# A change to a kernel

A Trainium2 kernel in Tile. Each change is traced through the code before it is run; then its result is given, and at the end why.

## The inputs

From the reference program:

~~~python
D_MODEL = 2048
BATCH = 1
SEQ = 512
DEPTH = 1
CHUNK = 64
D_MIX = D_MODEL
D_HGRN = D_MIX // 2
HGRN_HEAD_DIM = 128
HGRN_HEADS = D_HGRN // HGRN_HEAD_DIM
D_SSM = D_MIX - D_HGRN
SSM_HEAD_DIM = 64
SSM_HEADS = D_SSM // SSM_HEAD_DIM
SSM_GROUPS = 4
SSM_HPG = SSM_HEADS // SSM_GROUPS
SSM_STATE = 128
SSM_CONV = 4
SSM_CONV_DIM = D_SSM + 2 * SSM_GROUPS * SSM_STATE
D_IN_PROJ = 4 * D_HGRN + D_SSM + SSM_CONV_DIM + SSM_HEADS
D_FF = 5632
FFN_CONV = 3
N_MOD = 6
EPS = 1e-6
DT_MIN = 1e-3
DT_MAX = 1e-1
A_MIN = 1.0
A_MAX = 16.0
kernel_name = 'hybrid_hgrn2_ssd_convffn_adaln'
_first_inputs = setup_inputs
_narrow_inputs = setup_inputs
~~~

The reference program's inputs, by name, type and shape:

~~~text
x: float32 [1, 512, 2048]
c: float32 [1, 2048]
w_mod: float32 [1, 2048, 12288]
b_mod: float32 [1, 12288]
norm1_w: float32 [1, 2048]
w_in: float32 [1, 2048, 7184]
hgrn_lb: float32 [2, 1024]
hgrn_gnorm_w: float32 [1, 1024]
ssd_conv_w: float32 [1, 4, 2048]
ssd_conv_b: float32 [1, 2048]
ssd_dt_bias: float32 [1, 16]
ssd_a_log: float32 [1, 16]
ssd_d: float32 [1, 16]
ssd_norm_w: float32 [1, 1024]
w_out: float32 [1, 2048, 2048]
norm2_w: float32 [1, 2048]
ffn_w_up: float32 [1, 2048, 11264]
ffn_conv_w: float32 [1, 3, 11264]
ffn_conv_b: float32 [1, 11264]
ffn_w_down: float32 [1, 5632, 2048]
final_norm_w: float32 [2048]
~~~

## The kernel

This version passes the check below. Parts that the changes do not touch are left out, as marked.

~~~python
from contextlib import ExitStack
import concourse.bass as bass
from concourse import mybir
from concourse._compat import with_exitstack
from concourse.masks import make_identity
F32 = mybir.dt.float32
F32R = mybir.dt.float32r
I8 = mybir.dt.int8
AF = mybir.ActivationFunctionType
ALU = mybir.AluOpType
PSUM = bass.MemoryType.PSUM
P = 128
S = 512
NT = S // P
D = 2048
KT = D // P
DH = 1024
HEADS = 8
GROUPS = 4
HPG = 4
HD = 64
DFF = 5632
NF = DFF // P
EPS = 1e-6
C_Q, C_F, C_V, C_G, C_Z, C_X, C_B, C_C, C_DT = 0, 1024, 2048, 3072, 4096, 5120, 6144, 6656, 7168
SEGMENTS = ((0, 0, 2), (1, 0, 2), (2, 0, 4), (1, 2, 6), (0, 2, 8), (2, 4, 10), (1, 6, 12), (None, 0, 16),
            (2, 10, 16), (0, 8, 16), (1, 12, 16))
LEVELS = (1, 2, 4, 8, 16, 32, 64)
@with_exitstack
def hybrid_block_kernel(
    ctx: ExitStack,
    tc,
    x, c, w_mod, b_mod, norm1_w, w_in, hgrn_lb, hgrn_gnorm_w, ssd_conv_w, ssd_conv_b,
    ssd_dt_bias, ssd_a_log, ssd_d, ssd_norm_w, w_out, norm2_w, ffn_w_up, ffn_conv_w,
    ffn_conv_b, ffn_w_down, final_norm_w, out,
):
    nc = tc.nc
    xd = x.rearrange("b s d -> (b s) d")
    outd = out.rearrange("b s d -> (b s) d")
    wmod, win, wout, wup, wdn = w_mod[0], w_in[0], w_out[0], ffn_w_up[0], ffn_w_down[0]
    cst = ctx.enter_context(tc.tile_pool(name="cst", bufs=1))
    big = ctx.enter_context(tc.tile_pool(name="big", bufs=15))
    wst = ctx.enter_context(tc.tile_pool(name="wst", bufs=5))
    modp = ctx.enter_context(tc.tile_pool(name="modp", bufs=2))
    tmp = ctx.enter_context(tc.tile_pool(name="tmp", bufs=9))
    sml = ctx.enter_context(tc.tile_pool(name="sml", bufs=3))
    psa = ctx.enter_context(tc.tile_pool(name="psa", bufs=6, space=PSUM))
    psm = ctx.enter_context(tc.tile_pool(name="psm", bufs=2, space=PSUM))
    uid = [0]
    def nm(s):
        uid[0] += 1
        return f"{s}_{uid[0]}"
    def E(dtype=F32, name="e", tag="e"):
        return big.tile([P, 2048], dtype, tag=tag, name=nm(name), bufs={"e": 13, "y": 2, "a": 2}[tag])
    def T(name="t", dtype=F32):
        return tmp.tile([P, 512], dtype, tag="t", name=nm(name))
    def ACC(name="acc"):
        return psa.tile([P, 512], F32, tag="acc", name=nm(name))
    def MIS(name="mis"):
        return psm.tile([P, 512], F32, tag="mis", name=nm(name))
    def SM(cols, name="s"):
        return sml.tile([P, cols], F32, tag=f"s{cols}", name=nm(name))
    def CT(shape, name, dtype=F32):
        return cst.tile(shape, dtype, tag=name, name=name)
    V, A, G, PE = nc.vector, nc.scalar, nc.gpsimd, nc.tensor
    def bc(ap, shape):
        return ap.unsqueeze(len(ap.shape)).broadcast_to(shape)
    ident = CT([P, P], "ident")
    make_identity(nc, ident)
    ones = CT([P, P], "ones")
    V.memset(ones, 1.0)
    tri = CT([P, P], "tri")
    G.affine_select(out=tri, in_=ones, pattern=[[1, P]], base=0, channel_multiplier=-1,
                    compare_op=ALU.is_ge, fill=0.0)
    tri64 = CT([P, P], "tri64")
    V.tensor_copy(out=tri64, in_=tri)
    V.memset(tri64[0:64, 64:128], 0.0)
    suf = CT([P, P], "suf")
# ... lines 79 to 82 left out
    V.tensor_copy(out=l1m[0:64, 0:64], in_=suf[0:64, 0:64])
    V.tensor_scalar(out=l1m[64:128, 64:128], in0=tri[64:128, 64:128], scalar1=-1.0, scalar2=None, op0=ALU.mult)
    expo = CT([P, 32], "expo")
    V.memset(expo, -0.5)
    def vec_rows(parts, name, q=nc.gpsimd):
        rows = T(name + "r")
        r = 0
        for ap, k in parts:
            q.dma_start(out=rows[r:r + k, 0:P], in_=ap)
            r += k
        return rows, r, name
    def vec_t(rows, n, name):
        ps = MIS()
        PE.transpose(out=ps[:, 0:n], in_=rows[0:n, 0:P], identity=ident[0:n, 0:n])
        t = CT([P, n], name)
        V.tensor_copy(out=t, in_=ps[:, 0:n])
        return t
    def r1(ap):
        return ap.rearrange("o (r p) -> (o r) p", p=P)
    def r2(ap):
        return ap.rearrange("o w (r p) -> (o w r) p", p=P)
    rows_c = vec_rows([(r1(c), KT)], "cT", nc.sync)
    cT = vec_t(*rows_c)
    csig = SM(KT)
    A.activation(out=csig, in_=cT, func=AF.Sigmoid)
    V.tensor_tensor(out=cT, in0=cT, in1=csig, op=ALU.mult)
    def wchunk(dram, k0, nk, pieces):
        raw = wst.tile([P, 2, 512], F32, tag="raw", name=nm("raw"))
        hi = wst.tile([P, 2, 512], F32R, tag="hi", name=nm("whi"), bufs=2)
        lo = wst.tile([P, 2, 512], F32R, tag="lo", name=nm("wlo"), bufs=2)
        o = w = 0
        parts = []
        for c0, n in pieces:
            nc.sync.dma_start(
                out=raw[:, 0:nk, o:o + n],
                in_=dram[k0 * P:(k0 + nk) * P, c0:c0 + n].rearrange("(k p) n -> p k n", p=P))
            if n < P:
                shp = [P, nk, HD // n, n]
                parts.append((hi[:, 0:nk, o:o + HD].rearrange("p k (r n) -> p k r n", n=n),
                              hi[:, 0:nk, o + HD:o + P].rearrange("p k (r n) -> p k r n", n=n),
                              raw[:, 0:nk, o:o + n].unsqueeze(2).broadcast_to(shp)))
            else:
                w = o + n
            o += n
        if w:
            parts.insert(0, (hi[:, 0:nk, 0:w], lo[:, 0:nk, 0:w], raw[:, 0:nk, 0:w]))
        with tc.high_priority(offset=600):
            for h_, l_, r_ in parts:
                A.copy(out=h_, in_=r_)
                V.tensor_tensor(out=l_, in0=r_, in1=h_.bitcast(F32), op=ALU.subtract)
        return hi, lo
    def mm3(ps, lh, ll, rh, rl, first, last):
        PE.matmul(out=ps, lhsT=lh, rhs=rh, start=first, stop=False)
        PE.matmul(out=ps, lhsT=lh, rhs=rl, start=False, stop=False)
        PE.matmul(out=ps, lhsT=ll, rhs=rh, start=False, stop=last)
    modT = CT([P, 64], "modT")
    MCOL = {0: 0, 1: 16, 3: 32, 4: 48}
    def mod_unit(part, j4):
        acc = modp.tile([P, 512], F32, tag="macc", name=nm("macc"))
        c0 = part * D + j4 * 512
        for q in range(8):
            m = wst.tile([P, 2, 512], F32, tag="raw", name=nm("m"))
            nc.sync.dma_start(out=m, in_=wmod[q * 256:(q + 1) * 256, c0:c0 + 512].rearrange("(k p) n -> p k n", p=P))
            for k in range(2):
                kt = 2 * q + k
                if kt == 0:
                    V.tensor_scalar(out=acc, in0=m[:, k, :], scalar1=cT[:, kt:kt + 1], scalar2=None, op0=ALU.mult)
                else:
                    V.scalar_tensor_tensor(out=acc, in0=m[:, k, :], scalar=cT[:, kt:kt + 1], in1=acc,
                                           op0=ALU.mult, op1=ALU.add)
            if q < 7:
                yield
        ps = MIS()
        if part in (2, 5):
            PE.matmul(out=ps, lhsT=ones, rhs=acc, start=True, stop=True)
            g = gates[part][:, j4 * 512:(j4 + 1) * 512]
            V.tensor_tensor(out=g, in0=g, in1=ps, op=ALU.add)
        else:
            for i in range(4):
                PE.matmul(out=ps[:, i:i + 1], lhsT=acc[:, i * P:(i + 1) * P], rhs=ones[:, 0:1], start=True, stop=True)
            k = 4 * j4
            o = MCOL[part] + k
            V.tensor_tensor(out=modT[:, o:o + 4], in0=ps[:, 0:4], in1=bT[:, part * 16 + k:part * 16 + k + 4],
                            op=ALU.add)
            if part == 4:
                V.scalar_tensor_tensor(out=modT[:, o:o + 4], in0=modT[:, o:o + 4], scalar=1.0, in1=n2T[:, k:k + 4],
                                       op0=ALU.add, op1=ALU.mult)
        yield
    bg = []
    rate, credit = [0], [0]
    def tick(n=None):
        credit[0] += rate[0] if n is None else n
        while credit[0] >= 1:
            credit[0] -= 1
            while bg:
                if next(bg[0], "end") == "end":
                    bg.pop(0)
                else:
                    break
    def mod_pair(j2):
        acc = modp.tile([P, 512], F32, tag="macc", name=nm("macc"))
        for q in range(8):
            m = wst.tile([P, 2, 512], F32, tag="raw", name=nm("m"))
# ... lines 186 to 208 left out
    gates = {}
    def gate_tile(part):
        g = E(name="gate", tag="a")
        nc.scalar.dma_start(out=g, in_=b_mod[0, part * D:(part + 1) * D].partition_broadcast(P))
        gates[part] = g
    def rstd_of(ssq, n, width):
        ms = SM(n, "ms")
        V.tensor_scalar(out=ms, in0=ssq, scalar1=1.0 / width, scalar2=EPS, op0=ALU.mult, op1=ALU.add)
        r = SM(n, "rstd")
        G.tensor_tensor(out=r, in0=ms, in1=expo[:, 0:n], op=ALU.pow)
        return r
    def rstd_bcast(rs):
        ps = MIS()
        for t in range(NT):
            PE.matmul(out=ps[:, t * P:(t + 1) * P], lhsT=rs[:, t:t + 1].broadcast_to([P, P]), rhs=ident,
                      start=True, stop=True)
        return ps
    def transposed_one(src, dst, k0, t, evac, ps, n=4):
        for j in range(n):
            PE.transpose(out=ps[:, j * P:(j + 1) * P], in_=src[:, (k0 + j) * P:(k0 + j + 1) * P], identity=ident)
        o = dst.rearrange("p (j s) -> p j s", j=4)[:, k0 % 4:k0 % 4 + n, t * P:(t + 1) * P]
        i = ps[:, 0:n * P].rearrange("p (j s) -> p j s", j=n)
        if evac % 2:
            A.copy(out=o, in_=i)
        else:
            V.tensor_copy(out=o, in_=i)
    def modulate(src, kt, rb, a, sh, hi, lo):
        t = T("hm")
        V.scalar_tensor_tensor(out=t, in0=src, scalar=a, in1=rb, op0=ALU.mult, op1=ALU.mult)
        A.activation(out=hi, in_=t, func=AF.Identity, bias=sh)
        V.scalar_tensor_tensor(out=lo, in0=t, scalar=sh, in1=hi.bitcast(F32), op0=ALU.add, op1=ALU.subtract)
    xs_ = [E(name="x") for _ in range(NT)]
    xT = [E(name="xT", tag="a" if q == 3 else "e") for q in range(4)]
    def x_load(t):
        nc.sync.dma_start(out=xs_[t], in_=xd[t * P:(t + 1) * P, :])
    xr = {}
    def x_rstd(t):
        ssq = SM(1, "ssq")
        A.activation(out=xbc[t].rearrange("p b s -> p (b s)"), in_=xs_[t], func=AF.Square, accum_out=ssq)
        ms = SM(1, "ms")
        xr[t] = r = SM(1, "rstd")
        A.activation(out=ms, in_=ssq, func=AF.Copy, scale=1.0 / D, bias=EPS)
        G.tensor_tensor(out=r, in0=ms, in1=expo[:, 0:1], op=ALU.pow)
    def x_norm(t):
        A.activation(out=xs_[t], in_=xs_[t], func=AF.Copy, scale=xr[t])
        for q in range(4):
            transposed_one(xs_[t], xT[q], 4 * q, t, q < 3, ACC())
    hhi = [None] * KT
    hlo = [None] * KT
    htiles = {}
    def h_slot(kt):
        q, j = divmod(kt, 4)
        if j == 0:
            htiles[q] = (E(F32R, "hhi"), E(F32R, "hlo"))
        hi, lo = htiles[q]
        hhi[kt], hlo[kt] = hi[:, j * 512:(j + 1) * 512], lo[:, j * 512:(j + 1) * 512]
    def make_h1(kt):
        h_slot(kt)
        src = xT[kt // 4][:, (kt % 4) * 512:(kt % 4 + 1) * 512]
        t = T("hm")
        A.activation(out=t, in_=src, func=AF.Identity, scale=modT[:, 16 + kt:17 + kt], bias=modT[:, kt:kt + 1])
        A.copy(out=hhi[kt], in_=t)
        V.tensor_tensor(out=hlo[kt], in0=t, in1=hhi[kt].bitcast(F32), op=ALU.subtract)
    def make_h2(kt, src, rb):
        h_slot(kt)
        modulate(src, kt, rb, modT[:, 48 + kt:49 + kt], modT[:, 32 + kt:33 + kt], hhi[kt], hlo[kt])
    ytile = []
    def yv(t):
        return ytile[t // 2].rearrange("p (t f) -> p t f", t=2)[:, t % 2, :]
    xbc = {}
    def ssd_block(ps, g, which):
        ch = {0: 2 * g, 1: 2 * g + 1, 2: 8 + g, 3: 12 + g}[which]
        y = T("cy")
        A.activation(out=y, in_=ps, func=AF.Identity, scale=cwT[:, 48 + ch:49 + ch], bias=cbT[:, ch:ch + 1])
        for k in (1, 2, 3):
            V.scalar_tensor_tensor(out=y[:, k:], in0=ps[:, :S - k], scalar=cwT[:, (3 - k) * 16 + ch:(3 - k) * 16 + ch + 1],
                                   in1=y[:, k:], op0=ALU.mult, op1=ALU.add)
        A.activation(out=xbc[g][:, which, :], in_=y, func=AF.Silu)
    drm = ctx.enter_context(tc.tile_pool(name="drm", bufs=1, space=bass.MemoryType.DRAM))
    acrow = drm.tile([64, P], F32, tag="acrow", name="acrow")
# ... lines 289 to 291 left out
    e3 = CT([P, 3, 64], "e3")
    def ssd_dt(src):
        pt = MIS()
        for t in range(NT):
            PE.transpose(out=pt[:, t * P:(t + 1) * P], in_=src[:, t * P:(t + 1) * P], identity=ident)
        xb, e, z, z2, p = (T(s_)[:, 0:64] for s_ in ("xb", "en", "zz", "z2", "pp"))
        def c4(t_):
            return t_.rearrange("p (c h) -> p c h", c=4)
        V.tensor_tensor(out=c4(xb), in0=c4(pt)[:, :, 0:16], in1=dtb.unsqueeze(1).broadcast_to([P, 4, 16]), op=ALU.add)
        V.tensor_tensor(out=c4(xb), in0=c4(pt)[:, :, 64:80], in1=c4(xb), op=ALU.add)
        V.scalar_tensor_tensor(out=e, in0=xb, scalar=-1.0, in1=xb, op0=ALU.mult, op1=ALU.min)
        A.activation(out=e, in_=e, func=AF.Exp)
        V.tensor_scalar(out=z, in0=e, scalar1=2.0, scalar2=None, op0=ALU.add)
        V.reciprocal(out=z, in_=z)
        V.tensor_tensor(out=z, in0=z, in1=e, op=ALU.mult)
        V.tensor_tensor(out=z2, in0=z, in1=z, op=ALU.mult)
        V.tensor_scalar(out=p, in0=z2, scalar1=1.0 / 19, scalar2=None, op0=ALU.mult)
        for k in (17, 15, 13, 11, 9, 7, 5, 3):
            V.scalar_tensor_tensor(out=p, in0=p, scalar=1.0 / k, in1=z2, op0=ALU.add, op1=ALU.mult)
        V.scalar_tensor_tensor(out=p, in0=p, scalar=1.0, in1=z, op0=ALU.add, op1=ALU.mult)
        V.tensor_scalar(out=xb, in0=xb, scalar1=0.0, scalar2=None, op0=ALU.max)
        V.scalar_tensor_tensor(out=dtt, in0=p, scalar=2.0, in1=xb, op0=ALU.mult, op1=ALU.add)
        V.tensor_tensor(out=c4(dta), in0=c4(dtt), in1=an.unsqueeze(1).broadcast_to([P, 4, 16]), op=ALU.mult)
        pc = MIS()
        for i, m in enumerate((tri, suf, ones, tri64, l1m)):
            PE.matmul(out=pc[:, i * 64:(i + 1) * 64], lhsT=m, rhs=dta, start=True, stop=True)
        A.activation(out=e3.rearrange("p a b -> p (a b)"), in_=pc[:, 0:192], func=AF.Exp)
        V.tensor_scalar(out=negb[:, :, :, 0].rearrange("p h c -> p c h"),
                        in0=pc[:, 192:256].rearrange("p (c h) -> p c h", h=16),
                        scalar1=-1.0, scalar2=None, op0=ALU.mult)
        V.tensor_copy(out=negb[:, :, :, 1].rearrange("p h c -> p c h"),
                      in_=pc[:, 256:320].rearrange("p (c h) -> p c h", h=16))
        pr = MIS()
        PE.matmul(out=pr[0:64, 0:P], lhsT=dta, rhs=tri64, start=True, stop=True)
        ar = T("acr")
        V.tensor_copy(out=ar[0:64, 0:P], in_=pr[0:64, 0:P])
        nc.gpsimd.dma_start(out=acrow, in_=ar[0:64, 0:P])
    def ssd_mix(g):
# ... lines 330 to 333 left out
        dt3 = dtt.rearrange("p (c h) -> p c h", h=16)
        hs = slice(4 * g, 4 * g + 4)
        if not ytile:
            ytile.extend([E(name="y", tag="y"), E(name="y", tag="y")])
        ea = E(name="xdt", tag="a")
        xdt = ea[:, 0:1024].rearrange("p (c f) -> p c f", c=4)
        xdec = ea[:, 1024:2048].rearrange("p (c f) -> p c f", c=4)
        def ycols(cp):
            return ytile[cp].rearrange("p (t f) -> p t f", t=2)[:, :, g * 256:(g + 1) * 256]
        def h4(ap):
            return ap.rearrange("p c (h f) -> p c h f", h=4)
        ps = MIS()
        for t in range(NT):
            PE.matmul(out=ps[:, t * P:(t + 1) * P], lhsT=xb[:, 2, t * P:(t + 1) * P],
                      rhs=xb[:, 3, t * P:(t + 1) * P], start=True, stop=True)
            yield 0
        cbm = T("cbm")
        V.tensor_tensor(out=cbm.rearrange("p (c t) -> p c t", c=4), in0=ps.rearrange("p (c t) -> p c t", c=4),
                        in1=tri.unsqueeze(1).broadcast_to([P, 4, P]), op=ALU.mult)
        mt = {}
        def decay(h):
            hh = 4 * g + h
            m = mt[h] = T("mm")
            nc.gpsimd.dma_start(out=m.rearrange("p (c t) -> p c t", c=4),
                                in_=acrow.rearrange("(c h) t -> h c t", h=16)[hh].partition_broadcast(P))
            m8 = m.rearrange("p (a t) -> p a t", a=8)
            V.tensor_tensor(out=m8, in0=m8, in1=bc(negb[:, hh, :, :].rearrange("p c b -> p (c b)"), [P, 8, 64]),
                            op=ALU.add)
            V.tensor_scalar(out=m, in0=m, scalar1=0.0, scalar2=None, op0=ALU.min)
            A.activation(out=m, in_=m, func=AF.Exp)
            V.tensor_tensor(out=m, in0=m, in1=cbm, op=ALU.mult)
        decay(0)
        for cp in range(2):
            ps = MIS()
            for cc in range(2):
                for b in range(2):
                    t = 2 * cp + cc
                    PE.transpose(out=ps[:, cc * 256 + b * P:cc * 256 + (b + 1) * P], in_=xb[:, b, t * P:(t + 1) * P],
                                 identity=ident)
                    yield 0
            xv = ps.rearrange("p (c h f) -> p c h f", c=2, h=4)
            shp = [P, 2, 4, HD]
            c2 = slice(2 * cp, 2 * cp + 2)
            V.tensor_tensor(out=h4(xdt[:, c2, :]), in0=xv, in1=bc(dt3[:, c2, hs], shp), op=ALU.mult)
            V.tensor_tensor(out=h4(ycols(cp)), in0=xv,
                            in1=bc(dskip[:, hs].unsqueeze(1).broadcast_to([P, 2, 4]), shp), op=ALU.mult)
            V.tensor_tensor(out=h4(xdec[:, c2, :]), in0=h4(xdt[:, c2, :]), in1=bc(dec[:, c2, hs], shp), op=ALU.mult)
        bt = xb[:, 2, :].rearrange("p (c n) -> p c n", c=4)
        ps = MIS()
        for t in range(NT):
            PE.transpose(out=ps[:, t * P:(t + 1) * P], in_=xb[:, 2, t * P:(t + 1) * P], identity=ident)
            yield 0
        A.copy(out=bt, in_=ps.rearrange("p (c f) -> p c f", c=4))
        yield 3
        hst = []
        pst = None
        for cch in range(3):
            if cch % 2 == 0:
                pst = MIS()
            pc = pst[:, (cch % 2) * 256:(cch % 2 + 1) * 256]
            PE.matmul(out=pc, lhsT=bt[:, cch, :], rhs=xdec[:, cch, :], start=True, stop=True)
            yield 0
            hn = xb[:, cch // 2, (cch % 2) * 256:(cch % 2 + 1) * 256]
            if cch == 0:
                V.tensor_copy(out=hn, in_=pc)
            else:
                V.tensor_tensor(out=hn.rearrange("p (h f) -> p h f", h=4), in0=hst[-1].rearrange("p (h f) -> p h f", h=4),
                                in1=bc(cdb[:, cch, hs], [P, 4, HD]), op=ALU.mult)
                V.tensor_tensor(out=hn, in0=hn, in1=pc, op=ALU.add)
            hst.append(hn)
        for h in range(4):
            if h < 3:
                decay(h + 1)
            ps = MIS()
            for cch in range(4):
                PE.matmul(out=ps[:, cch * HD:(cch + 1) * HD], lhsT=mt[h][:, cch * P:(cch + 1) * P],
                          rhs=xdt[:, cch, h * HD:(h + 1) * HD], start=True, stop=True)
                yield 0
            for cp in range(2):
                yh = ycols(cp)[:, :, h * HD:(h + 1) * HD]
                V.tensor_tensor(out=yh, in0=yh, in1=ps[:, cp * 128:(cp + 1) * 128].rearrange("p (t f) -> p t f", t=2),
                                op=ALU.add)
            if h < 3:
                ps = MIS()
                cch = h + 1
                PE.matmul(out=ps[:, 0:256], lhsT=xb[:, 3, cch * P:(cch + 1) * P], rhs=hst[h], start=True, stop=True)
                t = T("yo")[:, 0:256]
                V.tensor_tensor(out=t.rearrange("p (h f) -> p h f", h=4),
                                in0=ps[:, 0:256].rearrange("p (h f) -> p h f", h=4),
                                in1=bc(eac[:, cch, hs], [P, 4, HD]), op=ALU.mult)
                yo = yv(cch)[:, g * 256:(g + 1) * 256]
                V.tensor_tensor(out=yo, in0=yo, in1=t, op=ALU.add)
                yield 0
    otile = []
    vtiles = {}
    orstd = CT([P, 8, 4], "orstd")
    def ov(t):
        return otile[t // 2].rearrange("p (t f) -> p t f", t=2)[:, t % 2, :]
    def hgrn_f(ps, h, f, k):
        A.activation(out=f, in_=ps, func=AF.Sigmoid)
        V.tensor_scalar(out=f, in0=f, scalar1=omlT[:, h:h + 1], scalar2=lbT[:, h:h + 1], op0=ALU.mult, op1=ALU.add)
        A.activation(out=k, in_=ps, func=AF.Sigmoid, scale=-1.0)
        V.tensor_scalar(out=k, in0=k, scalar1=omlT[:, h:h + 1], scalar2=None, op0=ALU.mult)
    def hgrn_q(ps):
        q = T("q")
        A.activation(out=q, in_=ps, func=AF.Sigmoid)
        V.tensor_tensor(out=q, in0=q, in1=ps, op=ALU.mult)
        return q
    def hgrn_mix(h, f, k, q):
        vt = vtiles[h // 4].rearrange("p (c n) -> p c n", c=4)[:, :, (h % 4) * P:(h % 4 + 1) * P]
        ps = MIS()
        for cch in range(4):
            sl = slice(cch * P, (cch + 1) * P)
            PE.matmul(out=ps[:, sl], lhsT=k[:, sl], rhs=q[:, sl], start=True, stop=True)
            yield 0
        att = T("att")
        V.tensor_tensor(out=att.rearrange("p (c t) -> p c t", c=4), in0=ps.rearrange("p (c t) -> p c t", c=4),
                        in1=ident.unsqueeze(1).broadcast_to([P, 4, P]), op=ALU.mult)
        V.tensor_tensor(out=q, in0=q, in1=f, op=ALU.mult)
        yield 2
        tcur = f
        for lv in LEVELS:
            nb = S // (2 * lv)
            ps = MIS()
            npc = P // (2 * lv)
            qv = q.rearrange("p (b two j) -> p b two j", two=2, j=lv)
            kv = k.rearrange("p (b two j) -> p b two j", two=2, j=lv)
            for cch in range(4):
                PE.matmul(out=ps[:, cch * 64:(cch + 1) * 64], lhsT=k[:, cch * P:(cch + 1) * P],
                          rhs=qv[:, cch * npc:(cch + 1) * npc, 1, :], start=True, stop=True)
                if cch < 3:
                    yield 0
            tv = tcur.rearrange("p (b two) -> p b two", two=2)
            V.tensor_tensor(out=qv[:, :, 1, :], in0=qv[:, :, 1, :], in1=bc(tv[:, :, 0], [P, nb, lv]), op=ALU.mult)
# ... lines 468 to 472 left out
            tcur = tv[:, :, 0]
            yield 2
        kt_ = T("Kt")[:, 0:3 * P]
        ps = MIS()
        for cch in range(3):
            PE.transpose(out=ps[:, cch * P:(cch + 1) * P], in_=k[:, cch * P:(cch + 1) * P], identity=ident)
            yield 0
        A.copy(out=kt_, in_=ps[:, 0:3 * P])
        yield 1
        ps = MIS()
        for cch in range(3):
            sl = slice(cch * P, (cch + 1) * P)
            PE.matmul(out=ps[:, sl], lhsT=kt_[:, sl], rhs=vt[:, cch, :], start=True, stop=True)
            yield 0
        st = T("st")
        V.tensor_copy(out=st[:, 0:P], in_=ps[:, 0:P])
        for cch in (1, 2):
            V.scalar_tensor_tensor(out=st[:, cch * P:(cch + 1) * P], in0=st[:, (cch - 1) * P:cch * P],
                                   scalar=tcur[:, cch:cch + 1], in1=ps[:, cch * P:(cch + 1) * P],
                                   op0=ALU.mult, op1=ALU.add)
        po = MIS()
        for cch in range(4):
            sl = slice(cch * P, (cch + 1) * P)
            PE.matmul(out=po[:, sl], lhsT=att[:, sl], rhs=vt[:, cch, :], start=True, stop=(cch == 0))
            yield 0
            if cch > 0:
                PE.matmul(out=po[:, sl], lhsT=q[:, sl], rhs=st[:, (cch - 1) * P:cch * P], start=False, stop=True)
                yield 0
        if not otile:
            otile.extend([E(name="o"), E(name="o")])
        for cp in range(2):
            A.copy(out=otile[cp].rearrange("p (t f) -> p t f", t=2)[:, :, h * P:(h + 1) * P],
                   in_=po[:, cp * 256:(cp + 1) * 256].rearrange("p (t f) -> p t f", t=2))
        sq = SM(4, "osq")
        for cch in range(4):
            junk = SM(P, "junk")
            A.activation(out=junk, in_=ov(cch)[:, h * P:(h + 1) * P], func=AF.Square, accum_out=sq[:, cch:cch + 1])
        r = rstd_of(sq, 4, P)
        V.tensor_copy(out=orstd[:, h, :], in_=r)
    active, waiting = [], []
    def small(n=1):
        for g_ in active:
            g_[1] -= 1
        for _ in range(n):
            while len(active) < 2 and waiting:
                active.append([waiting.pop(0), 0])
            for g_ in active:
                if g_[1] <= 0:
                    active.remove(g_)
                    w = next(g_[0], None)
                    if w is not None:
                        g_[1] = w
                        active.append(g_)
                    break
    def drain():
        while active or waiting:
            small()
    def feat_group(pieces, blocks, chunk_src=win, kts=range(0, KT, 2), accs=None, span=(0, KT)):
        accs = accs or [ACC() for _ in blocks]
        for k0 in kts:
            hi, lo = wchunk(chunk_src, k0, 2, pieces)
            tick()
            for kk in range(2):
                kt = k0 + kk
                for a_, b_ in zip(accs, blocks):
                    lh, ll = hi[:, kk, b_], lo[:, kk, b_]
                    if pieces[0][1] < P:
                        PE.matmul(out=a_, lhsT=lh, rhs=hhi[kt], start=kt == span[0], stop=False)
                        PE.matmul(out=a_, lhsT=lh, rhs=hlo[kt], start=False, stop=kt == span[1] - 1)
                    else:
                        mm3(a_, lh, ll, hhi[kt], hlo[kt], kt == span[0], kt == span[1] - 1)
                    small()
        return accs
    def tok_group(dram, c0, lhi, llo, order, w=512, before=None):
        accs = [ACC()[:, 0:w] for _ in range(NT)]
        n = len(order)
        for i in range(0, n, 2):
            if before:
                before(order[i])
            hi, lo = wchunk(dram, order[i], 2, [(c0, w)])
            tick()
            for kk in range(2):
                kt = order[i] + kk
                for t in range(NT):
                    ts = slice(t * P, (t + 1) * P)
                    mm3(accs[t], lhi[kt][:, ts], llo[kt][:, ts], hi[:, kk, 0:w], lo[:, kk, 0:w],
                        i + kk == 0, i + kk == n - 1)
                    small()
        return accs
    def bl(i):
        return slice(i * P, (i + 1) * P)
    lmask = {}
    def level_masks():
        one8 = tmp.tile([P, 256], I8, tag="t", name="one8")
        V.memset(one8, 1)
        for h in LEVELS:
            nb = P // (2 * h)
            m = CT([P, 256], f"lm{h}", I8)
            G.affine_select(out=m, in_=one8, pattern=[[0, 4], [-2 * h, nb], [0, h]], base=0,
                            channel_multiplier=1, compare_op=ALU.is_ge, fill=0.0)
            G.affine_select(out=m, in_=m, pattern=[[0, 4], [2 * h, nb], [0, h]], base=h - 1,
                            channel_multiplier=-1, compare_op=ALU.is_ge, fill=0.0)
            lmask[h] = m
    sets = {
        0: [([(C_X, 256), (C_B, P), (C_C, P)], [(0, 0), (0, 1), (0, 2), (0, 3)]),
            ([(C_X + 256, 256)], [(1, 0), (1, 1)])],
        1: [([(C_X + 512, 256), (C_B + 2 * P, P), (C_C + 2 * P, P)], [(2, 0), (2, 1), (2, 2), (2, 3)]),
            ([(C_B + P, P), (C_C + P, P)], [(1, 2), (1, 3)])],
        2: [([(C_X + 768, 256), (C_B + 3 * P, P), (C_C + 3 * P, P)], [(3, 0), (3, 1), (3, 2), (3, 3)]),
            ([(C_DT, 16)], [None])],
    }
    for g in range(4):
# ... lines 585 to 588 left out
    def advance(p, q=8):
        while steps and steps[0] <= (p, q):
            next(gens[steps.pop(0)[0]], None)
    for t in range(NT):
        x_load(t)
    rows_1 = vec_rows([(r1(b_mod), 96), (r1(norm1_w), 16), (r1(norm2_w), 16)], "p1", nc.sync)
    for t in range(NT):
        x_rstd(t)
        x_norm(t)
# ... lines 598 to 606 left out
    def v_group(grp):
        accs = tok_group(win, C_V + 512 * grp, hhi, hlo, list(range(KT)), before=lambda kt: advance(*divmod(9 + 2 * kt + 45, 9)) if not grp else None)
        vt = E(name="v")
        vtiles[grp] = vt
        for t in range(NT):
            A.copy(out=vt[:, t * 512:(t + 1) * 512], in_=accs[t])
    for st, k0, k1 in SEGMENTS:
        if k0 == 2 and st == 1:
            p2 = vec_t(*rows_2)
            gnT, snT, cwT, cbT = p2[:, 0:8], p2[:, 8:16], p2[:, 16:80], p2[:, 80:96]
            lb0, lb1 = p2[:, 96:104], p2[:, 104:112]
            lmx = SM(8)
            V.tensor_tensor(out=lmx, in0=lb0, in1=lb1, op=ALU.max)
            lbT, omlT = CT([P, 8], "lbT"), CT([P, 8], "omlT")
            le0, le1 = SM(8), SM(8)
            V.tensor_tensor(out=le0, in0=lb0, in1=lmx, op=ALU.subtract)
            V.tensor_tensor(out=le1, in0=lb1, in1=lmx, op=ALU.subtract)
            A.activation(out=le0, in_=le0, func=AF.Exp)
            A.activation(out=le1, in_=le1, func=AF.Exp)
            V.tensor_tensor(out=le1, in0=le1, in1=le0, op=ALU.add)
            V.reciprocal(out=le1, in_=le1)
            V.tensor_tensor(out=lbT, in0=le0, in1=le1, op=ALU.mult)
            V.tensor_scalar(out=omlT, in0=lbT, scalar1=-1.0, scalar2=1.0, op0=ALU.mult, op1=ALU.add)
            rows_h = T("ph")[:, 0:48]
            for i, ap in enumerate((ssd_dt_bias, ssd_a_log, ssd_d)):
                nc.gpsimd.dma_start(out=rows_h[:, 16 * i:16 * i + 16], in_=ap[0].partition_broadcast(P))
            dtb, an, dskip = (CT([P, 16], s_) for s_ in ("dtb", "an", "dskip"))
            V.tensor_copy(out=dtb, in_=rows_h[:, 0:16])
            V.tensor_copy(out=dskip, in_=rows_h[:, 32:48])
            A.activation(out=an, in_=rows_h[:, 16:32], func=AF.Exp)
            V.tensor_scalar(out=an, in0=an, scalar1=-1.0, scalar2=None, op0=ALU.mult)
        if st is None:
            v_group(0)
            continue
        accs = [[ACC() for _ in b] for _, b in sets[st]]
        for ka in range(k0, k1, 2):
            advance(ka // 2)
            for (pieces, blocks), ac in zip(sets[st], accs):
                feat_group(pieces, [bl(i) for i in range(len(blocks))], kts=[ka], accs=ac, span=(k0, k1))
            n_piece += 1
            tgt = n_piece * 7 // 2
            advance(*divmod(9 + tgt, 9))
        for (_, blocks), ac in zip(sets[st], accs):
            for b_, a_ in zip(blocks, ac):
                src, d_ = (a_, dtraw) if b_ is None else (a_, xbc[b_[0]][:, b_[1], :])
                if st not in seen:
                    A.copy(out=d_, in_=src)
                else:
                    V.tensor_tensor(out=d_, in0=d_, in1=src, op=ALU.add)
                if k1 == KT and b_ is not None:
                    ssd_block(d_, *b_)
        if k1 == KT and st == 2:
            ssd_dt(dtraw)
        seen.add(st)
    for g in (0, 3, 2, 1):
        waiting.append(ssd_mix(g))
    v_group(1)
    bg.extend(mod_unit(4, j) for j in range(4))
    for pr in range(4):
        h0 = 2 * pr
        rate[0] = 0.5
        accs = feat_group([(C_F + P * h0, 256), (C_Q + P * h0, 256)], [bl(i) for i in range(4)])
        fkt = E(name="FK", tag="a").rearrange("p (a s) -> p a s", a=4)
        for i in range(2):
            f_, k_ = fkt[:, 2 * i, :], fkt[:, 2 * i + 1, :]
            hgrn_f(accs[i], h0 + i, f_, k_)
            waiting.append(hgrn_mix(h0 + i, f_, k_, hgrn_q(accs[2 + i])))
    gate_tile(2)
    bg.extend([mod_unit(2, j) for j in range(4)] + [mod_unit(3, j) for j in range(4)])
    rate[0] = 1.5
    for j in range(2):
        accs = tok_group(win, C_Z + 512 * j, hhi, hlo, list(range(KT)))
        ysq = SM(8, "ysq")
        for t in range(NT):
            sg = T("zs")
            A.activation(out=sg, in_=accs[t], func=AF.Silu)
            yo = yv(t)[:, j * 512:(j + 1) * 512]
            V.tensor_tensor(out=yo, in0=yo, in1=sg, op=ALU.mult)
            for i in range(2):
                A.activation(out=sg[:, 0:256], in_=yo[:, i * 256:(i + 1) * 256], func=AF.Square,
                             accum_out=ysq[:, 2 * t + i:2 * t + i + 1])
        r = rstd_of(ysq, 8, 256)
        for t in range(NT):
            yo = yv(t)[:, j * 512:(j + 1) * 512]
            for i in range(2):
                V.tensor_scalar(out=yo[:, i * 256:(i + 1) * 256], in0=yo[:, i * 256:(i + 1) * 256],
                                scalar1=r[:, 2 * t + i:2 * t + i + 1], scalar2=None, op0=ALU.mult)
    mhi, mlo = [None] * KT, [None] * KT
    mt_ = {}
    def make_mix(kt):
        q, j = divmod(kt, 4)
        if q not in mt_:
            mt_[q] = (E(F32R, "mhi"), E(F32R, "mlo"))
        hi, lo = mt_[q][0][:, j * 512:(j + 1) * 512], mt_[q][1][:, j * 512:(j + 1) * 512]
        mhi[kt], mlo[kt] = hi, lo
        src, col, w = (ov, kt, gnT[:, kt:kt + 1]) if kt < 8 else (yv, kt - 8, snT[:, kt - 8:kt - 7])
        ps = MIS()
        for t in range(NT):
            PE.transpose(out=ps[:, t * P:(t + 1) * P], in_=src(t)[:, col * P:(col + 1) * P], identity=ident)
        A.activation(out=hi, in_=ps, func=AF.Copy, scale=w)
        V.scalar_tensor_tensor(out=lo, in0=ps, scalar=w, in1=hi.bitcast(F32), op0=ALU.mult, op1=ALU.subtract)
    for j in range(2):
        accs = tok_group(win, C_G + 512 * j, hhi, hlo, list(range(KT)))
        if j:
            drain()
        for kt in range(8 + 4 * j, 12 + 4 * j):
            make_mix(kt)
        for t in range(NT):
            sg = T("gs")
            A.activation(out=sg, in_=accs[t], func=AF.Silu)
            for i in range(4):
                h = 4 * j + i
                o = ov(t)[:, h * P:(h + 1) * P]
                V.scalar_tensor_tensor(out=o, in0=o, scalar=orstd[:, h, t:t + 1], in1=sg[:, i * P:(i + 1) * P],
                                       op0=ALU.mult, op1=ALU.mult)
    order = list(range(8, 16)) + list(range(0, 8))
    for kt in range(8):
        make_mix(kt)
    x1 = []
    for t in range(NT):
        x1t = E(name="x1")
        nc.sync.dma_start(out=x1t, in_=xd[t * P:(t + 1) * P, :])
        x1.append(x1t)
    x1T = []
    ssq2 = CT([P, 4, 5], "ssq2")
    for q in range(4):
        x1T.append(E(name="x1T", tag=("y", "y", "a", "e")[q]))
    for n, (c0, w) in enumerate(((0, 512), (512, 512), (1024, 512), (1536, 256), (1792, 256))):
        accs = tok_group(wout, c0, mhi, mlo, order, w)
        cs = slice(c0, c0 + w)
        with tc.high_priority(offset=2000 if n == 4 else 0):
            for t in range(NT):
                m = T("g1")[:, 0:w]
                V.tensor_tensor(out=m, in0=accs[t], in1=gates[2][:, cs], op=ALU.mult)
                V.tensor_tensor(out=x1[t][:, cs], in0=x1[t][:, cs], in1=m, op=ALU.add)
                A.activation(out=m, in_=x1[t][:, cs], func=AF.Square, accum_out=ssq2[:, t, n:n + 1])
                transposed_one(x1[t], x1T[c0 // 512], c0 // P, t, t if n < 4 else 1, MIS(), w // P)
    tick(99)
    with tc.high_priority(offset=2000):
        ssqs = SM(4, "ssq")
        V.tensor_reduce(out=ssqs, in_=ssq2, op=ALU.add, axis=mybir.AxisListType.X)
        rb = rstd_bcast(rstd_of(ssqs, 4, D))
    for kt in range(KT):
        make_h2(kt, x1T[kt // 4][:, (kt % 4) * 512:(kt % 4 + 1) * 512], rb)
    fcw = CT([P, 3 * 2 * NF], "fcw")
    fcb = CT([P, 2 * NF], "fcb")
    fw = r2(ffn_conv_w)
    for i in range(3):
        rows = T("fr")
        nc.scalar.dma_start(out=rows[0:2 * NF, 0:P], in_=fw[i * 2 * NF:(i + 1) * 2 * NF, :])
        ps = MIS()
        PE.transpose(out=ps[:, 0:2 * NF], in_=rows[0:2 * NF, 0:P], identity=ident[0:2 * NF, 0:2 * NF])
        V.tensor_copy(out=fcw[:, i * 2 * NF:(i + 1) * 2 * NF], in_=ps[:, 0:2 * NF])
    rows = T("fr")
    nc.scalar.dma_start(out=rows[0:2 * NF, 0:P], in_=r1(ffn_conv_b))
    ps = MIS()
    PE.transpose(out=ps[:, 0:2 * NF], in_=rows[0:2 * NF, 0:P], identity=ident[0:2 * NF, 0:2 * NF])
    V.tensor_copy(out=fcb, in_=ps[:, 0:2 * NF])
    gate_tile(5)
    bg.extend(mod_unit(5, j) for j in range(4))
    rate[0] = 1
    ahi, alo = [None] * NF, [None] * NF
    def conv3(ps, ch):
        y = T("fy")
        A.activation(out=y, in_=ps, func=AF.Identity, scale=fcw[:, 4 * NF + ch:4 * NF + ch + 1], bias=fcb[:, ch:ch + 1])
        V.scalar_tensor_tensor(out=y[:, 1:], in0=ps[:, :S - 1], scalar=fcw[:, 2 * NF + ch:2 * NF + ch + 1], in1=y[:, 1:],
                               op0=ALU.mult, op1=ALU.add)
        V.scalar_tensor_tensor(out=y[:, 2:], in0=ps[:, :S - 2], scalar=fcw[:, ch:ch + 1], in1=y[:, 2:],
                               op0=ALU.mult, op1=ALU.add)
        return y
    def up(u):
        f0 = 2 * u
        accs = feat_group([(f0 * P, 256), (DFF + f0 * P, 256)], [bl(0), bl(2), bl(1), bl(3)], chunk_src=wup)
        unit = E(F32R, "act", tag=("y", "y", "a")[u % 3])
        for i in range(2):
            f = f0 + i
            yg = conv3(accs[2 * i], f)
            yv_ = conv3(accs[2 * i + 1], NF + f)
            A.activation(out=yg, in_=yg, func=AF.Silu)
            V.tensor_tensor(out=yg, in0=yg, in1=yv_, op=ALU.mult)
            ahi[f], alo[f] = unit[:, i * 512:(i + 1) * 512], unit[:, 1024 + i * 512:1024 + (i + 1) * 512]
            A.copy(out=ahi[f], in_=yg)
            V.tensor_tensor(out=alo[f], in0=yg, in1=ahi[f].bitcast(F32), op=ALU.subtract)
    def down(p):
        for q in range(4):
            accs = tok_group(wdn, q * 512, ahi, alo, list(range(4 * p, 4 * p + 4)))
            cs = slice(q * 512, (q + 1) * 512)
            for t in range(NT):
                m = T("g2")
                V.tensor_tensor(out=m, in0=accs[t], in1=gates[5][:, cs], op=ALU.mult)
                V.tensor_tensor(out=x1[t][:, cs], in0=x1[t][:, cs], in1=m, op=ALU.add)
    def down_last(p):
        whi, wlo = [], []
        for q in range(4):
            whi.append(E(F32R, "dhi").rearrange("p (k n) -> p k n", k=4))
            wlo.append(E(F32R, "dlo").rearrange("p (k n) -> p k n", k=4))
            for h in range(2):
                raw = wst.tile([P, 2, 512], F32, tag="raw", name=nm("raw"))
                k0 = 4 * p + 2 * h
                nc.sync.dma_start(out=raw, in_=wdn[k0 * P:(k0 + 2) * P, q * 512:(q + 1) * 512].rearrange(
                    "(k p) n -> p k n", p=P))
                hs = slice(2 * h, 2 * h + 2)
                A.copy(out=whi[q][:, hs, :], in_=raw)
                V.tensor_tensor(out=wlo[q][:, hs, :], in0=raw, in1=whi[q][:, hs, :].bitcast(F32), op=ALU.subtract)
        cuts = ((0, 512), (512, 512), (1024, 512), (1536, 256), (1792, 256))
        for t in range(NT):
            ts = slice(t * P, (t + 1) * P)
            sq = SM(5, "fsq")
            for n, (c0, w) in enumerate(cuts):
                acc = ACC()[:, 0:w]
                q, o = divmod(c0, 512)
                for k in range(4):
                    f = 4 * p + k
                    mm3(acc, ahi[f][:, ts], alo[f][:, ts], whi[q][:, k, o:o + w], wlo[q][:, k, o:o + w], k == 0, k == 3)
                cs = slice(c0, c0 + w)
                m = T("g2")[:, 0:w]
                V.tensor_tensor(out=m, in0=acc, in1=gates[5][:, cs], op=ALU.mult)
                V.tensor_tensor(out=x1[t][:, cs], in0=x1[t][:, cs], in1=m, op=ALU.add)
                A.activation(out=m, in_=x1[t][:, cs], func=AF.Square, accum_out=sq[:, n:n + 1])
# ... lines 826 to 841 left out
    NP = NF // 4
# ... lines 843 to 852 left out
_INS = ['x', 'c', 'w_mod', 'b_mod', 'norm1_w', 'w_in', 'hgrn_lb', 'hgrn_gnorm_w', 'ssd_conv_w', 'ssd_conv_b',
        'ssd_dt_bias', 'ssd_a_log', 'ssd_d', 'ssd_norm_w', 'w_out', 'norm2_w', 'ffn_w_up', 'ffn_conv_w',
        'ffn_conv_b', 'ffn_w_down', 'final_norm_w']
_OUTS = [((1, 512, 2048), 'float32')]
def kernel(**inputs):
# ... lines 858 to 863 left out
    for name in _INS:
        a = _np.ascontiguousarray(inputs[name])
        arrays[f"in_{name}_dram"] = a
        args.append(nc.dram_tensor(f"in_{name}_dram", a.shape, mybir.dt.from_np(a.dtype), kind="ExternalInput").ap())
    for i, (shape, dtype) in enumerate(_OUTS):
        import numpy as np
        args.append(nc.dram_tensor(f"out_{i}_dram", shape, mybir.dt.from_np(np.dtype(dtype)), kind="ExternalOutput").ap())
# ... lines 871 to 875 left out
~~~

## The check

Each version is built for the chip and then run in the instruction-level simulator with its race detector on. The run must end, and the outputs must be finite and agree with the reference within bounds. A version can fail by a data race, a semaphore race, a deadlock, NaN or inf, wrong values, a read of memory that it has not written, or a refusal by the build. The simulator fills memory that was never written with NaN and refuses most reads of bytes that still belong to an earlier tile. Tile gives a tile its slot at its first write; tiles of one tag take their slots in the order in which the code first writes them, while other ready work may be reordered; a deadlock over slots is found when the kernel is built.

## Change 1, to the kernel above

~~~diff
--- before.py
+++ after.py
@@ -44,8 +44,7 @@
     modp = ctx.enter_context(tc.tile_pool(name="modp", bufs=2))
     tmp = ctx.enter_context(tc.tile_pool(name="tmp", bufs=9))
     sml = ctx.enter_context(tc.tile_pool(name="sml", bufs=3))
-    psa = ctx.enter_context(tc.tile_pool(name="psa", bufs=6, space=PSUM))
-    psm = ctx.enter_context(tc.tile_pool(name="psm", bufs=2, space=PSUM))
+    psa = ctx.enter_context(tc.tile_pool(name="psa", bufs=8, space=PSUM))
     uid = [0]
     def nm(s):
         uid[0] += 1
@@ -55,9 +54,9 @@
     def T(name="t", dtype=F32):
         return tmp.tile([P, 512], dtype, tag="t", name=nm(name))
     def ACC(name="acc"):
-        return psa.tile([P, 512], F32, tag="acc", name=nm(name))
+        return psa.tile([P, 512], F32, tag="bank", name=nm(name))
     def MIS(name="mis"):
-        return psm.tile([P, 512], F32, tag="mis", name=nm(name))
+        return psa.tile([P, 512], F32, tag="bank", name=nm(name))
     def SM(cols, name="s"):
         return sml.tile([P, cols], F32, tag=f"s{cols}", name=nm(name))
     def CT(shape, name, dtype=F32):
@@ -409,6 +408,7 @@
                 PE.matmul(out=ps[:, cch * HD:(cch + 1) * HD], lhsT=mt[h][:, cch * P:(cch + 1) * P],
                           rhs=xdt[:, cch, h * HD:(h + 1) * HD], start=True, stop=True)
                 yield 0
+            yield 3
             for cp in range(2):
                 yh = ycols(cp)[:, :, h * HD:(h + 1) * HD]
                 V.tensor_tensor(out=yh, in0=yh, in1=ps[:, cp * 128:(cp + 1) * 128].rearrange("p (t f) -> p t f", t=2),
@@ -671,26 +671,6 @@
             f_, k_ = fkt[:, 2 * i, :], fkt[:, 2 * i + 1, :]
             hgrn_f(accs[i], h0 + i, f_, k_)
             waiting.append(hgrn_mix(h0 + i, f_, k_, hgrn_q(accs[2 + i])))
-    gate_tile(2)
-    bg.extend([mod_unit(2, j) for j in range(4)] + [mod_unit(3, j) for j in range(4)])
-    rate[0] = 1.5
-    for j in range(2):
-        accs = tok_group(win, C_Z + 512 * j, hhi, hlo, list(range(KT)))
-        ysq = SM(8, "ysq")
-        for t in range(NT):
-            sg = T("zs")
-            A.activation(out=sg, in_=accs[t], func=AF.Silu)
-            yo = yv(t)[:, j * 512:(j + 1) * 512]
-            V.tensor_tensor(out=yo, in0=yo, in1=sg, op=ALU.mult)
-            for i in range(2):
-                A.activation(out=sg[:, 0:256], in_=yo[:, i * 256:(i + 1) * 256], func=AF.Square,
-                             accum_out=ysq[:, 2 * t + i:2 * t + i + 1])
-        r = rstd_of(ysq, 8, 256)
-        for t in range(NT):
-            yo = yv(t)[:, j * 512:(j + 1) * 512]
-            for i in range(2):
-                V.tensor_scalar(out=yo[:, i * 256:(i + 1) * 256], in0=yo[:, i * 256:(i + 1) * 256],
-                                scalar1=r[:, 2 * t + i:2 * t + i + 1], scalar2=None, op0=ALU.mult)
     mhi, mlo = [None] * KT, [None] * KT
     mt_ = {}
     def make_mix(kt):
@@ -703,14 +683,39 @@
         ps = MIS()
         for t in range(NT):
             PE.transpose(out=ps[:, t * P:(t + 1) * P], in_=src(t)[:, col * P:(col + 1) * P], identity=ident)
+            yield 0
         A.activation(out=hi, in_=ps, func=AF.Copy, scale=w)
         V.scalar_tensor_tensor(out=lo, in0=ps, scalar=w, in1=hi.bitcast(F32), op0=ALU.mult, op1=ALU.subtract)
+        made.add(kt)
+    made = set()
+    def need_mix(kt):
+        while not {kt, kt + 1} <= made:
+            small()
+    gate_tile(2)
+    bg.extend([mod_unit(2, j) for j in range(4)] + [mod_unit(3, j) for j in range(4)])
+    rate[0] = 1.5
+    for j in range(2):
+        accs = tok_group(win, C_Z + 512 * j, hhi, hlo, list(range(KT)))
+        ysq = SM(8, "ysq")
+        for t in range(NT):
+            sg = T("zs")
+            A.activation(out=sg, in_=accs[t], func=AF.Silu)
+            yo = yv(t)[:, j * 512:(j + 1) * 512]
+            V.tensor_tensor(out=yo, in0=yo, in1=sg, op=ALU.mult)
+            for i in range(2):
+                A.activation(out=sg[:, 0:256], in_=yo[:, i * 256:(i + 1) * 256], func=AF.Square,
+                             accum_out=ysq[:, 2 * t + i:2 * t + i + 1])
+        r = rstd_of(ysq, 8, 256)
+        for t in range(NT):
+            yo = yv(t)[:, j * 512:(j + 1) * 512]
+            for i in range(2):
+                V.tensor_scalar(out=yo[:, i * 256:(i + 1) * 256], in0=yo[:, i * 256:(i + 1) * 256],
+                                scalar1=r[:, 2 * t + i:2 * t + i + 1], scalar2=None, op0=ALU.mult)
+        waiting.extend(make_mix(kt) for kt in range(8 + 4 * j, 12 + 4 * j))
     for j in range(2):
         accs = tok_group(win, C_G + 512 * j, hhi, hlo, list(range(KT)))
         if j:
             drain()
-        for kt in range(8 + 4 * j, 12 + 4 * j):
-            make_mix(kt)
         for t in range(NT):
             sg = T("gs")
             A.activation(out=sg, in_=accs[t], func=AF.Silu)
@@ -719,9 +724,8 @@
                 o = ov(t)[:, h * P:(h + 1) * P]
                 V.scalar_tensor_tensor(out=o, in0=o, scalar=orstd[:, h, t:t + 1], in1=sg[:, i * P:(i + 1) * P],
                                        op0=ALU.mult, op1=ALU.mult)
+        waiting.extend(make_mix(kt) for kt in range(4 * j, 4 * j + 4))
     order = list(range(8, 16)) + list(range(0, 8))
-    for kt in range(8):
-        make_mix(kt)
     x1 = []
     for t in range(NT):
         x1t = E(name="x1")
@@ -732,7 +736,7 @@
     for q in range(4):
         x1T.append(E(name="x1T", tag=("y", "y", "a", "e")[q]))
     for n, (c0, w) in enumerate(((0, 512), (512, 512), (1024, 512), (1536, 256), (1792, 256))):
-        accs = tok_group(wout, c0, mhi, mlo, order, w)
+        accs = tok_group(wout, c0, mhi, mlo, order, w, before=need_mix)
         cs = slice(c0, c0 + w)
         with tc.high_priority(offset=2000 if n == 4 else 0):
             for t in range(NT):
~~~

### Trace

1. The diff in order.
 - Pools: `psm` (2 banks) goes and `psa` grows from 6 to 8. `ACC` and `MIS` now share tag `bank`.
 - `ssd_mix`: a `yield 3` stands between the four matmuls of head h and the adds into `ycols`.
 - The C_Z block moves below `make_mix`, unchanged, plus a `waiting.extend` of kt 8..11, then 12..15.
 - `make_mix` becomes a generator (`yield 0` per transpose, `made.add(kt)` at its end). `made` and `need_mix` are new.
 - C_G loop: direct `make_mix` calls go, and kt 0..3 then 4..7 are queued after each half's gating.
 - `for kt in range(8): make_mix(kt)` goes, and the output projection gets `before=need_mix`.
 - Tags touched: `bank`, and `e` through `mhi`/`mlo`.

2. PSUM space: a [P,512] F32 tile is 2 KiB, one bank. Eight tiles of one tag take all 8 banks, and no second PSUM pool is left among the printed pools. The sum equals the old 6+2, so no space refusal.

3. Could sharing the tag starve accumulators? The widest segment set is 4+2=6 accumulators, and mod units take a MIS briefly, which fits. In the mix phase `tok_group` holds 4, two active generators hold about one each, and a mod unit takes one: 7. Each open tile's closing matmuls are not first writes, so they can go while a later first write waits. The Trainium skill says two engines on one bank and quadrant collide, but two live tiles never share a bank here. Closed.

4. The `yield 3`: does `ps` or `mt[h]` change meanwhile? `mt[h+1]` is another tile, and `ps` is rebound only after the adds, at `ps = MIS()` under `if h < 3`. The generator's local `ps` survives the yield. The cost is about 16 short stalls, mostly filled by the partner generator. Closed.

5. Are the values `make_mix` reads final? kt 8..11 read `yv` columns 0..511, scaled by the Z half j=0 before the extend; 12..15 follow j=1. kt 0..3 are queued after the G half j=0 gated heads 0..3, and 4..7 after j=1. The queue is FIFO, so the eight hgrn generators start first. Heads 0..3 must be finished before the j=0 gating: `small` calls by then are 64 (v_group 1) + 256 (four feat groups) + 128 (Z) + 64 (G) = 512. Four ssd generators take about 39 each, near 156, and four hgrn near 48 each, near 192 (a few lines of both are left out), together about 350. Heads 4..7 are covered by `drain()` at j=1. Values are ordered correctly.

6. Names: `made` is assigned before any generator body runs. `need_mix(kt)` loops on `small()` until kt and kt+1 are made. `order` steps through even kt, so first it checks 8,9, then on to 14,15, 0,1, ..., 6,7. Generators 4..7 are in `waiting`, so the Python loop ends. Closed as a tracing matter.

7. Slots of tag `e`: 13 (`bufs={"e": 13, ...}`). Each `mt_[q]` takes two, `mhi` and `mlo`, at their first writes. During C_G: the h tiles take 8, `otile` 2, `vtiles[1]` 1, and the q=2 pair 2, which makes 13. Could the q=3 pair, possibly emitted in G j=1, stick? It would wait for an h tile; the last `tok_group` goes kt 0..15 and needs no new `e` tile, so h tiles come free. Closed.

8. Now the order of first writes near the output projection. `drain()` at j=1 runs the queued kt 8..15 and 0..3, so pairs q=2, q=3 and q=0 are written: 6 slots. Then comes
 `waiting.extend(make_mix(kt) for kt in range(4 * j, 4 * j + 4))`
 with j=1, which only queues 4..7; no body runs. The next code is
 `x1t = E(name="x1")` / `nc.sync.dma_start(out=x1t, in_=xd[...])` for four t: four `e` first writes. Only afterwards does the first `tok_group(wout, ...)` call `small()`, where make_mix(4) creates the q=1 pair. So in code order all four `x1` tiles precede the q=1 `mhi` and `mlo`.

9. Count what is live when q=1 comes:
 - q=2, q=3, q=0 pairs: 6. They are `lhi`/`llo` of all five projection groups.
 - `x1`: 4. They are updated by the projection and again in `down`, so live to near the end.
 - `otile`: 2. make_mix(4..7) transpose `ov(t)` for t=0..3, and `ov` picks `otile[t // 2]`, so both are still to be read by kt 7.
 That is 12 of 13.

10. Follow the writes. make_mix(4) writes `hi` by `A.activation(out=hi, ...)`: the q=1 `mhi` takes slot 13. Then `V.scalar_tensor_tensor(out=lo, ...)` is the first write of the q=1 `mlo`: a 14th tile. Which of the 13 can be released?
 - `otile[0]`, `otile[1]`: only after the transposes of kt 7. The transposes of 5, 6 and 7 go to `bank` tiles and might run ahead of the stuck `lo`. Is that enough to free `otile`? This must be tested against the banks.

11. `bank` at that point: the projection's 4 accumulators are first written at order[0]=8, by `tok_group` before the later smalls. With 16 kt × 4 smalls = 64 calls and two generators active, mix 4..7 (about 20 steps) are emitted during kt 8..12. So the first writes are those of the 4 accs and of the ps of kt 4, 5, 6, 7, interleaved: 8 banks in all. ps 4..7 can each be held, pending `lo`. The transposes of kt 7 could therefore run if all four got banks, which would free both `otile` slots and hand one to `mlo`. Step 10's closed circle is then not certain from the banks alone; it depends on other users of `bank`.

12. Other users: `tick()` in the same `tok_group` drives `bg` at rate 1.5. Eight mod units of 8 ticks each are 64 steps, and Z and G give 4×8 ticks×1.5 = 48 steps. Units 7 and 8 remain, so about 16 steps fall into the first projection group's 8 ticks (12 steps). Unit 7 ends at its 8th step, in the 6th tick, past the emission of mix 4..7 in the first three ticks. Its MIS queues behind them and does not steal their banks. G's previous accumulators are evacuated through T tiles into `o` and come free. So ps 4..7 and the four accumulators fit in exactly 8.

13. Does kt 7's ps get its transposes? Its inputs are `otile` heads gated in G j=1, ready. `ident` is constant. With ps 7 granted, the last reads of `otile` finish with no `e` slot needed. Then both `otile` slots free, `mlo` takes one, `lo` runs for kt 4..7 and the banks drain. The `x1T` tile of tag `e` takes the other: 6+4+2+1=13. This escape needs the tile writes to be granted in code order per tag across independent tags, with the PE transposes let past the blocked `lo`. The statement that other ready work may be reordered allows it.

14. Weighing. The riskiest access is the first write of q=1 `mlo` behind four `x1` tiles. In code order 14 `e` tiles are live, against 13. It is rescued only if the transposes of kt 5..7 run ahead of the blocked VectorE write, on exactly 8 banks. A `bank` tile kept by anything else closes the cycle; the rescue has no spare bank. No other fault was found, so the forecast is a slot deadlock, found when the kernel is built, with a real possibility of passing.

Verdict before the run: it deadlocks (chance of passing: 42 in 100).

### Result

The version deadlocked.

~~~text
DeadlockException: Deadlock detected!
Tile v_472_2829 (needed by I-2830, InstTensorCopy from kernel.py::612) is waiting for a slot of tag 'e' of pool 'big' (bufs=13); all of that tag's slots are held by hhi_142_762, hhi_209_1144, hhi_281_1578, hhi_57_312, hlo_143_763, hlo_210_1145, hlo_282_1579, hlo_58_313, v_315_1825, xbc_12_122, xbc_13_123, xbc_14_124, xbc_15_125.
Tile mis_485_2877 (needed by I-2878, InstMatmult from kernel.py::408) is waiting for a slot of tag 'bank' of pool 'psa' (bufs=8); all of that tag's slots are held by acc_412_2433, acc_413_2434, acc_414_2435, acc_415_2436, acc_473_2834, acc_474_2835, acc_475_2836, acc_476_2837.
Tile whi_557_3367 (needed by I-3371, InstTensorCopy from kernel.py::130) is waiting for a slot of tag 'hi' of pool 'wst' (bufs=2); all of that tag's slots are held by whi_542_3259, whi_553_3326.
Tile raw_595_3625 (needed by I-3628, InstDMACopy from kernel.py::115) is waiting for a slot of tag 'raw' of pool 'wst' (bufs=5); all of that tag's slots are held by raw_556_3366, raw_567_3430, raw_575_3482, raw_582_3535, raw_592_3589.
If the tiles on a line above must be live at the same time, raise bufs= for their tag or give some of them another tag.
  line 875, in kernel: with _tile.TileContext(nc) as tc:
~~~

## Trying a fix

Tag `e` is full: eight h tiles, v_315 and four `xbc`. So v_472 cannot start, and acc_412 to acc_415, the sums of `v_group(1)`, keep four banks. The next group's acc_473 to acc_476 take the other four. An `xbc` goes free only when its `ssd_mix` ends, but after 64 calls of `small()` none has ended, and mis_485 now queues behind the accumulators. FK likely waits behind `xdt` on tag `a`. Step 3 left out the earlier group's accumulators. The shared tag set this off: `MIS` needs banks that accumulators cannot take, so the 6 and 2 split returns. The same slip in `e` is mended too: six mix tiles, two `otile`, four `x1` and the q=1 pair make 14, so the `x1` loads move behind the first projection group.

~~~diff
--- before.py
+++ after.py
@@ -45,5 +45,6 @@
     tmp = ctx.enter_context(tc.tile_pool(name="tmp", bufs=9))
     sml = ctx.enter_context(tc.tile_pool(name="sml", bufs=3))
-    psa = ctx.enter_context(tc.tile_pool(name="psa", bufs=8, space=PSUM))
+    psa = ctx.enter_context(tc.tile_pool(name="psa", bufs=6, space=PSUM))
+    psm = ctx.enter_context(tc.tile_pool(name="psm", bufs=2, space=PSUM))
     uid = [0]
     def nm(s):
@@ -55,7 +56,7 @@
         return tmp.tile([P, 512], dtype, tag="t", name=nm(name))
     def ACC(name="acc"):
-        return psa.tile([P, 512], F32, tag="bank", name=nm(name))
+        return psa.tile([P, 512], F32, tag="acc", name=nm(name))
     def MIS(name="mis"):
-        return psa.tile([P, 512], F32, tag="bank", name=nm(name))
+        return psm.tile([P, 512], F32, tag="mis", name=nm(name))
     def SM(cols, name="s"):
         return sml.tile([P, cols], F32, tag=f"s{cols}", name=nm(name))
@@ -728,8 +729,4 @@
     order = list(range(8, 16)) + list(range(0, 8))
     x1 = []
-    for t in range(NT):
-        x1t = E(name="x1")
-        nc.sync.dma_start(out=x1t, in_=xd[t * P:(t + 1) * P, :])
-        x1.append(x1t)
     x1T = []
     ssq2 = CT([P, 4, 5], "ssq2")
@@ -738,4 +735,9 @@
     for n, (c0, w) in enumerate(((0, 512), (512, 512), (1024, 512), (1536, 256), (1792, 256))):
         accs = tok_group(wout, c0, mhi, mlo, order, w, before=need_mix)
+        if n == 0:
+            for t in range(NT):
+                x1t = E(name="x1")
+                nc.sync.dma_start(out=x1t, in_=xd[t * P:(t + 1) * P, :])
+                x1.append(x1t)
         cs = slice(c0, c0 + w)
         with tc.high_priority(offset=2000 if n == 4 else 0):
~~~

The `ssd_mix` tiles again have two banks of their own, so `xbc` goes free and v_472 starts. At the q=1 pair `e` holds 6+2+2=10; the fourth `x1` then waits only for `otile`, whose last transposes need no `x1`. The new risk is two `mod_unit(2)` tiles filling `mis` while `gates[2]` waits on tag `a` for heads 4 and 5: those end near call 474, the second unit near 488. That margin is thin but positive. Chance of passing: 79 in 100.

The patched version passed the check.

The run confirms that the patched version builds and passes; it was not run on a chip. The patch cures the bank circle with the two `mis` banks. It gives up the shared PSUM tag, and the `x1` loads now follow the first projection group. Their move was not tested alone, so the 14-tile count is not proven to block. The FK reading and call counts 474 and 488 rest partly on left-out lines. On the printed lines an `xbc` tile is last read by head 2's matmul with `rhs=hst[h]`, so it can go free before its `ssd_mix` ends; each `ssd_mix` still has to get that far.

## Why change 1 failed

The rule, from the message, is that a tile waits until its tag has a free slot. A circle arises when the slot's holder can be freed only by work that needs what the waiter's inputs hold. Before the change `psm` kept two banks that no accumulator could take, so `ssd_mix` could reach its last use of its `xbc` tile and free it even while accumulators held all six banks of `psa`.

On a chip. The build stops while the instructions are being ordered, so no program exists and nothing reaches a chip.

The trace in hindsight. Outcome right, cause wrong: steps 8 to 14 blame `mlo` behind the `x1` tiles, but the build stopped earlier, at `v_group(1)`. Step 3 met the real place and closed it falsely: "`tok_group` holds 4" omits the next group's four accumulators, and 4+4 already fill all 8. Step 5's "about 39 each, near 156" is 43 on the printed yields, 172 for four. Step 12's "Units 7 and 8 remain, so about 16 steps" forgets `mod_unit(4, j)`: 32 steps, 16 ticked at rate 0.5, so 16+64−48=32 remain. Whether the `x1` order alone blocks was not run; the patched version writes `x1` only after the first projection group.

To carry over. When accumulators and scratch tiles are merged into one PSUM tag, count two consecutive accumulator groups at once, and check whether evacuating the first needs a slot that only the scratch user's progress can free.
